# A change to a kernel

A Trainium2 kernel in raw Bass. Each change is traced through the code before it is run; then its result is given, and at the end why.

## The inputs

From the reference program:

~~~python
D_MODEL = 1024
BATCH = 1
SEQ = 256
DEPTH = 2
D_MIX = D_MODEL
N_MIXERS = 4
D_GROUP = D_MIX // N_MIXERS
HEADS_PER_MIXER = 4
HEAD_DIM = D_GROUP // HEADS_PER_MIXER
POOL_WINDOWS = (2, 4, 8, 16)
CONV_WIDTH = 3
CHUNK = 128
D_FF = 2816
D_IN = D_GROUP * 7
SPLITS = tuple(D_GROUP * i for i in (1, 2, 3, 4, 5, 6))
ALPHA = (2 * DEPTH) ** 0.25
BETA = (8 * DEPTH) ** -0.25
LN_EPS = 1e-5
kernel_name = "hybrid_headgroup_fourier_pool_conv_gmlp_encoder"
_drawn_inputs = setup_inputs
def setup_inputs(seed: int = 0) -> dict:
    key = jax.random.key(seed)
    ks = jax.random.split(key, 24)
    L = DEPTH
    def nrm(k, shape, scale):
        return jax.random.normal(k, shape, jnp.float32) * scale
    return {
        "x": nrm(ks[0], (BATCH, SEQ, D_MODEL), 1.0),
        "ffn1_w_gate": nrm(ks[1], (L, D_MODEL, D_FF), D_MODEL ** -0.5),
        "ffn1_w_up": nrm(ks[2], (L, D_MODEL, D_FF), D_MODEL ** -0.5),
        "ffn1_w_down": nrm(ks[3], (L, D_FF, D_MODEL), BETA * D_FF ** -0.5),
        "ln1_g": 1.0 + nrm(ks[4], (L, D_MODEL), 0.05),
        "ln1_b": nrm(ks[5], (L, D_MODEL), 0.02),
        "mix_w_in": nrm(ks[6], (L, D_MODEL, D_IN), D_MODEL ** -0.5),
        "pool_w": nrm(ks[7], (L, HEADS_PER_MIXER, HEAD_DIM, HEAD_DIM), HEAD_DIM ** -0.5),
        "pool_scale": 1.0 + nrm(ks[8], (L, D_GROUP), 0.1),
        "conv_w": nrm(ks[9], (L, CONV_WIDTH, D_GROUP), CONV_WIDTH ** -0.5),
        "gmlp_ln_g": 1.0 + nrm(ks[10], (L, D_GROUP), 0.05),
        "gmlp_ln_b": nrm(ks[11], (L, D_GROUP), 0.02),
        "gmlp_w_s": nrm(ks[12], (L, HEADS_PER_MIXER, CHUNK, CHUNK), CHUNK ** -0.5),
        "gmlp_b_s": 1.0 + nrm(ks[13], (L, HEADS_PER_MIXER, CHUNK), 0.02),
        "mix_w_out": nrm(ks[14], (L, D_MIX, D_MODEL), BETA * D_MIX ** -0.5),
        "ln2_g": 1.0 + nrm(ks[15], (L, D_MODEL), 0.05),
        "ln2_b": nrm(ks[16], (L, D_MODEL), 0.02),
        "ffn2_w_gate": nrm(ks[17], (L, D_MODEL, D_FF), D_MODEL ** -0.5),
        "ffn2_w_up": nrm(ks[18], (L, D_MODEL, D_FF), D_MODEL ** -0.5),
        "ffn2_w_down": nrm(ks[19], (L, D_FF, D_MODEL), BETA * D_FF ** -0.5),
        "ln3_g": 1.0 + nrm(ks[20], (L, D_MODEL), 0.05),
        "ln3_b": nrm(ks[21], (L, D_MODEL), 0.02),
    }
def setup_inputs(seed=0):
    import zlib
    import numpy as np
    out = dict(_drawn_inputs(seed))
    spreads = {}
    factors = {'pool_scale': 10.966, 'gmlp_ln_g': 17.499, 'gmlp_ln_b': 43.366, 'gmlp_b_s': 22.001}
    for name, (base, spread) in spreads.items():
        noise = np.random.default_rng([zlib.crc32(name.encode()), seed]).standard_normal(out[name].shape)
        drawn = base * np.exp(spread * noise) if base else spread * noise
        out[name] = __import__('jax').numpy.asarray(drawn.astype(out[name].dtype))
    for name, factor in factors.items():
        out[name] = (out[name] * factor).astype(out[name].dtype)
    return out
~~~

## The kernel

This version passes the check below. Parts that the changes do not touch are left out, as marked.

~~~python
from contextlib import ExitStack
import numpy as np
import concourse.bass as bass
from concourse import mybir
ALU = mybir.AluOpType
ACT = mybir.ActivationFunctionType
F32 = mybir.dt.float32
F32R = mybir.dt.float32r
P = 128
LAYERS = 2
SEQ = 256
D = 1024
DFF = 2816
GROUP = 256
HEADS = 4
HEAD = GROUP // HEADS
# ... lines 17 to 19 left out
LN_EPS = 1e-5
TT = SEQ // P
KT = D // P
HALF = D // 2
CT = GROUP // P
CHUNKS = DFF // P
W = 1024
MIX_PAIRS = 8
MIX_SINGLES = 6
PAIRS = 2 * CHUNKS + MIX_PAIRS
SINGLES = 2 * CHUNKS + MIX_SINGLES
FFN_PAIR0 = (0, CHUNKS + MIX_PAIRS)
FFN_SINGLE0 = (0, CHUNKS + MIX_SINGLES)
MIX_PAIR0 = CHUNKS
MIX_SINGLE0 = CHUNKS
LAST_SINGLE = (CHUNKS - 1, CHUNKS + MIX_SINGLES - 1, SINGLES - 1)
STAGES = 3
LN_COUNTS = 6
MIX_COUNTS = 21
def build(nc, x, ffn_pairs, ffn_singles, mix_pairs, mix_singles, ln_params, v_params, gate_bias,
          pool_w, small, spatial_w, ident_c, dft_channels, dft_tokens, pool_matrix, out):
    with ExitStack() as ctx:
        def sb(name, shape, dt=F32):
            return ctx.enter_context(nc.sbuf_tensor(name, shape, dt))
        def sem(name):
            return ctx.enter_context(nc.semaphore(name))
        raw_pair = sb("raw_pair", [P, 2, 2 * W])
        raw_single = sb("raw_single", [P, 2, W])
        hi_pair = sb("hi_pair", [P, 2, 2, W], F32R)
        lo_pair = sb("lo_pair", [P, 2, 2, W], F32R)
        hi_single = sb("hi_single", [P, 2, W], F32R)
        lo_single = sb("lo_single", [P, 2, W], F32R)
        x_tok = sb("x_tok", [P, TT, D])
        xT_hi = sb("xT_hi", [P, KT, SEQ], F32R)
        xT_lo = sb("xT_lo", [P, KT, SEQ], F32R)
        res = sb("res", [P, D])
        res_hi = sb("res_hi", [P, TT, D], F32R)
        res_lo = sb("res_lo", [P, TT, D], F32R)
        silu_g = sb("silu_g", [P, 2, SEQ])
        hid = sb("hid", [P, 2, SEQ])
        hid_hi = sb("hid_hi", [P, 2, SEQ], F32R)
# ... lines 61 to 69 stand in the diff
        bias_s = sb("bias_s", [P, CT, CHUNK])
        pool_bd = sb("pool_bd", [P, CT, P])
        chan = sb("chan", [P, 4 * CT])
        ws = sb("ws", [P, HEADS, CHUNK])
        ident = sb("ident", [P, P])
# ... lines 75 to 82 left out
        v_mid = sb("v_mid", [P, GROUP])
# ... lines 84 to 86 left out
        conv = sb("conv", [P, SEQ])
        mixed = sb("mixed", [P, CT, SEQ])
        y_full = sb("y_full", [P, CT, SEQ])
        yT_hi = sb("yT_hi", [P, KT, SEQ], F32R)
# ... lines 91 to 97 stand in the diff
        pair_used, single_used = sem("pair_used"), sem("single_used")
        x_landed = [sem(f"x_landed{t}") for t in range(TT)]
        x_ready = sem("x_ready")
        transposed = sem("transposed")
        xT_hi_ready, xT_lo_ready = sem("xT_hi_ready"), sem("xT_lo_ready")
        res_step, res_ready = sem("res_step"), sem("res_ready")
        silu_ready, hid_step, hid_ready = sem("silu_ready"), sem("hid_step"), sem("hid_ready")
        acc_done = sem("acc_done")
        ln_step, var_ready, std_ready = sem("ln_step"), sem("var_ready"), sem("std_ready")
        const_landed, ident_landed = sem("const_landed"), sem("ident_landed")
        ident_ready, bd_zeroed, pad_zeroed = sem("ident_ready"), sem("bd_zeroed"), sem("pad_zeroed")
        params_landed = sem("params_landed")
        mix_step = sem("mix_step")
        p_ready, aT_ready, y1_ready = sem("p_ready"), sem("aT_ready"), sem("y1_ready")
        v_var_ready, v_std_ready, v_ready = sem("v_var_ready"), sem("v_std_ready"), sem("v_ready")
        c_ready, z_ready = sem("c_ready"), sem("z_ready")
        dft1_done, pool_done, dft2_done = sem("dft1_done"), sem("pool_done"), sem("dft2_done")
        pooled_ready, pool_w_done, scaled_ready = sem("pooled_ready"), sem("pool_w_done"), sem("scaled_ready")
        spatial_done, mixed_ready = sem("spatial_done"), sem("mixed_ready")
        ya_hi_ready, ya_ready, yb_ready = sem("ya_hi_ready"), sem("ya_ready"), sem("yb_ready")
        yc_ready, yd_ready = sem("yc_ready"), sem("yd_ready")
        stored = sem("stored")
        dve_passed, pool_passed = sem("dve_passed"), sem("pool_passed")
        FREE_PAIR_TILES = 4
        FREE_SINGLES = 2
        PARAM_LOADS = 9
        CONST_LOADS = 3
        def pair_tiles(l, n, i=0):
            return (2 * PAIRS) * l + 2 * n + 4 * i
        def singles(l, n, i=0):
            return SINGLES * l + n + 2 * i
        def pair_loads(l, n, i=0):
            return (PAIRS // 2) * l + n // 2 + i
        def single_loads(l, n, i=0):
            return (SINGLES // 2) * l + n // 2 + i
        block = ctx.enter_context(nc.Block())
# ... lines 134 to 141 stand in the diff
            def ffn_pair(l, f, j, i=0):
                load_pair(l, FFN_PAIR0[f] + j, ffn_pairs[f, (l * CHUNKS + j) + 2 * i], i)
            def ffn_single(l, f, j, i=0):
                load_single(l, FFN_SINGLE0[f] + j, ffn_singles[f, (l * CHUNKS + j) + 2 * i], i)
            def mix_pair(l, g):
                load_pair(l, MIX_PAIR0 + g, mix_pairs[l * MIX_PAIRS + g])
            def mix_single(l, g):
                load_single(l, MIX_SINGLE0 + g, mix_singles[l * MIX_SINGLES + g])
            for t in range(TT):
                sp.dma_start(x_tok[:, t, :], x[t * P:(t + 1) * P, :]).then_inc(x_landed[t], 16)
# ... lines 152 to 185 left out
        def _(pool):
# ... lines 187 to 193 left out
            def residual(l, s):
                scale = ALPHA if s == 1 else 2 * ALPHA
                for t in range(TT):
                    n = TT * STAGES * l + TT * s + t
                    pool.wait_ge(x_ready, 2 * n + 2)
                    if t > 0:
                        pool.wait_ge(res_ready, n)
                    nc.gpsimd.sem_inc(pool_passed, 1)
                    nc.gpsimd.tensor_scalar(res[:, :], x_tok[:, t, :], scale, 0.0, ALU.mult, ALU.add)\
                        .then_inc(res_step, 1)
                    pool.wait_ge(res_step, 2 * n + 1)
                    nc.gpsimd.sem_inc(pool_passed, 1)
                    nc.gpsimd.tensor_scalar(res_hi[:, t, :], res[:, :], 1.0, 0.0, ALU.mult, ALU.add)\
                        .then_inc(res_step, 1)
                    pool.wait_ge(res_step, 2 * n + 2)
                    nc.gpsimd.tensor_tensor(res_lo[:, t, :], res[:, :], res_hi[:, t, :].bitcast(F32),
                                            ALU.subtract).then_inc(res_ready, 1)
            with pool.Fori(0, LAYERS) as l:
                residual(l, 0)
                pool.dma_start(ln[:, :, :], ln_params[l].partition_broadcast(P)).then_inc(params_landed, 16)
                pool.dma_start(vln[:, :, :], v_params[l].partition_broadcast(P)).then_inc(params_landed, 16)
                for hh in range(2):
                    at = slice(hh * HEAD, (hh + 1) * HEAD)
                    pool.dma_start(bias_s[at, :, :], gate_bias[l, hh].partition_broadcast(HEAD))\
                        .then_inc(params_landed, 16)
                    pool.dma_start(pool_bd[at, :, at], pool_w[l, hh]).then_inc(params_landed, 16)
                pool.dma_start(chan[:, :], small[l]).then_inc(params_landed, 16)
                pool.dma_start(ws[:, 0:2, :], spatial_w[l, :, 0:2, :]).then_inc(params_landed, 16)
                pool.dma_start(ws[:, 2:4, :], spatial_w[l, :, 2:4, :]).then_inc(params_landed, 16)
                residual(l, 1)
                residual(l, 2)
        @block.scalar
        def _(act):
# ... lines 227 to 234 stand in the diff
            def hi_of_single(l, n, i=0):
# ... lines 236 to 253 stand in the diff
                    .then_inc(silu_ready, 1)
            def ffn(l, f, after_20, after_21):
                def step(j, i=0):
                    silu(l, f, j, i)
                    hi_of_pair(l, FFN_PAIR0[f] + j + 2, i)
                    hi_of_single(l, FFN_SINGLE0[f] + j + 1, i)
                step(0)
                with act.Fori(0, 9) as i:
                    step(1, i)
                    step(2, i)
                step(19)
                silu(l, f, 20)
                after_20()
                silu(l, f, 21)
                after_21()
# ... lines 269 to 276 stand in the diff
                    hi_of_pair(l, MIX_PAIR0 + g)
                def mix_single(g):
                    hi_of_single(l, MIX_SINGLE0 + g)
                def into_mixer_20():
                    mix_pair(0)
# ... lines 282 to 293 stand in the diff
                for t in range(TT):
                    act.wait_ge(pair_used, pair_tiles(l, MIX_PAIR0 + 2) + FREE_PAIR_TILES)
# ... lines 296 to 302 stand in the diff
                act.wait_ge(pair_used, pair_tiles(l, MIX_PAIR0 + 4) + FREE_PAIR_TILES)
                copy(c_gate[:, :], work[:, 1, 0:SEQ]).then_inc(c_ready, 1)
                mix_pair(5)
                for t in range(TT):
                    act.wait_ge(dft1_done, TT * l + t + 1)
                    copy(y1[:, t, :], acc[:, TT + t, :]).then_inc(y1_ready, 1)
                mix_single(2)
                act.wait_ge(pair_used, pair_tiles(l, MIX_PAIR0 + 5) + FREE_PAIR_TILES)
                act.wait_ge(z_ready, CT * l + 1)
                copy(c_gate[:, :], work[:, 3, 0:SEQ]).then_inc(c_ready, 1)
# ... lines 313 to 318 left out
                copy(yT_hi[:, 0:2, :], acc[:, 1, :].rearrange("p (c n) -> p c n", c=CT))\
                    .then_inc(ya_hi_ready, 1)
                mix_pair(7)
                act.wait_ge(pool_w_done, l + 1)
                act.wait_ge(yc_ready, CT * l + CT)
                for c in range(CT):
                    nc.scalar.activation(y_full[:, c, :], work[:, 3, c * SEQ:(c + 1) * SEQ], ACT.Copy,
                                         scale=chan[:, c:c + 1]).then_inc(scaled_ready, 1)
                mix_single(4)
# ... lines 328 to 342 stand in the diff
                        .then_inc(lo_pair_ready, 1)
            def lo_of_single(l, n, i=0):
                dve.wait_ge(hi_single_ready, singles(l, n, i) + 1)
# ... lines 346 to 393 stand in the diff
                dve.wait_ge(silu_ready, n + 1)
                b = j % 2
                up = work[:, 2 * b + 1, 0:SEQ]
                nc.vector.tensor_tensor(hid[:, b, :], silu_g[:, b, :], up, ALU.mult).then_inc(hid_step, 1)
                dve.wait_ge(hid_step, 2 * n + 1)
                nc.vector.tensor_copy(hid_hi[:, b, :], hid[:, b, :]).then_inc(hid_step, 1)
# ... lines 400 to 406 stand in the diff
                    lo_of_single(l, FFN_SINGLE0[f] + j + 1, i)
                step(0)
                with dve.Fori(0, 9) as i:
                    step(1, i)
                    step(2, i)
# ... lines 412 to 417 stand in the diff
            nc.vector.sem_inc(lo_single_ready, FREE_SINGLES)
            for t in range(TT):
                dve.wait_ge(x_landed[t], 16)
# ... lines 421 to 428 stand in the diff
                    lo_of_pair(l, MIX_PAIR0 + g)
                def mix_single(g):
                    lo_of_single(l, MIX_SINGLE0 + g)
# ... lines 432 to 450 stand in the diff
                dve.wait_ge(pair_used, pair_tiles(l, MIX_PAIR0 + 2) + FREE_PAIR_TILES)
                for t in range(TT):
                    dve.wait_ge(p_ready, TT * l + t + 1)
# ... lines 454 to 465 stand in the diff
                def conv_group(c, h_at, b_at):
                    dve.wait_ge(c_ready, CT * l + c + 1)
                    nc.vector.tensor_tensor(z_pad[:, 1:SEQ + 1], c_gate[:, :], h_at, ALU.mult).then_inc(z_ready, 1)
# ... lines 469 to 471 left out
                    chain(nc.vector.tensor_scalar(conv[:, :], z_pad[:, 0:SEQ], w(0), None, ALU.mult))
                    for k in (1, 2):
                        chain(nc.vector.scalar_tensor_tensor(conv[:, :], z_pad[:, k:k + SEQ], w(k), conv[:, :],
                                                             ALU.mult, ALU.add))
                    dve.wait_ge(single_used, singles(l, MIX_SINGLE0 + c) + 1 + FREE_SINGLES)
                    chain(nc.vector.tensor_tensor(y_full[:, c, :], conv[:, :], b_at, ALU.mult))
                    chain(nc.vector.tensor_copy(yT_hi[:, 4 + c, :], y_full[:, c, :]))
                    nc.vector.tensor_tensor(yT_lo[:, 4 + c, :], y_full[:, c, :], yT_hi[:, 4 + c, :].bitcast(F32),
                                            ALU.subtract).then_inc(yc_ready, 1)
# ... lines 481 to 486 left out
                for c in range(CT):
                    last = nc.vector.tensor_tensor(
# ... lines 489 to 494 left out
                nc.vector.tensor_tensor(yT_lo[:, 0:2, :], acc[:, 1, :].rearrange("p (c n) -> p c n", c=CT),
                                        yT_hi[:, 0:2, :].bitcast(F32), ALU.subtract).then_inc(ya_ready, 1)
# ... lines 497 to 499 left out
                nc.vector.tensor_tensor(yT_lo[:, 2:4, :], y_full[:, :, :], yT_hi[:, 2:4, :].bitcast(F32),
                                        ALU.subtract).then_inc(yb_ready, 1)
                mix_single(4)
                dve.wait_ge(pair_used, pair_tiles(l, MIX_PAIR0 + 6) + FREE_PAIR_TILES)
                dve.wait_ge(mixed_ready, CT * (l + 1))
                dve.wait_ge(yb_ready, l + 1)
                chain(nc.vector.tensor_tensor(y_full[:, :, :], mixed[:, :, :],
                                              work[:, 1, :].rearrange("p (c n) -> p c n", c=CT), ALU.mult))
                chain(nc.vector.tensor_copy(yT_hi[:, 6:8, :], y_full[:, :, :]))
                nc.vector.tensor_tensor(yT_lo[:, 6:8, :], y_full[:, :, :], yT_hi[:, 6:8, :].bitcast(F32),
                                        ALU.subtract).then_inc(yd_ready, 1)
                assert count[0] == MIX_COUNTS, count
# ... lines 512 to 539 stand in the diff
                    for h in range(2):
                        cols = slice(h * HALF, (h + 1) * HALF)
                        nc.tensor.matmul(acc[:, 2 * t + h, :], ident_r[:, :], res_hi[:, t, cols],
                                         start=True, stop=False)
                        nc.tensor.matmul(acc[:, 2 * t + h, :], ident_r[:, :], res_lo[:, t, cols],
                                         start=False, stop=False)
            def channels_major(l, n, a, dst, i=0):
                pe.wait_ge(lo_pair_ready, pair_tiles(l, n, i) + a + 1 + FREE_PAIR_TILES)
                for k in range(KT):
                    at = slice(k * P, (k + 1) * P)
                    last = exact(dst, hi_pair[:, n % 2, a, at], lo_pair[:, n % 2, a, at],
# ... lines 551 to 606 stand in the diff
                    n = MIX_SINGLE0 + c
                    pe.wait_ge(lo_single_ready, singles(l, n) + 1 + FREE_SINGLES)
                    for k in range(KT):
                        at = slice(k * P, (k + 1) * P)
                        last = exact(work[:, 2, c * SEQ:(c + 1) * SEQ], hi_single[:, n % 2, at],
                                     lo_single[:, n % 2, at], xT_hi[:, k, :], xT_lo[:, k, :],
                                     k == 0, k == KT - 1)
                    last.then_inc(single_used, 1)
                channels_major(l, MIX_PAIR0 + 3, 0, work[:, 1, 0:SEQ])
# ... lines 616 to 619 left out
                for t in range(TT):
                    for c in range(CT):
                        last = nc.tensor.matmul(acc[:, TT + t, c * 2 * P:(c + 1) * 2 * P],
                                                aT[:, c, t * P:(t + 1) * P], dft_ch[:, :], start=True, stop=True)
                    last.then_inc(dft1_done, 1)
# ... lines 625 to 629 left out
                for g in range(HEADS):
                    dst = work[(g % 2) * HEAD:(g % 2 + 1) * HEAD, 0, (g // 2) * SEQ:(g // 2 + 1) * SEQ]
                    for t in range(TT):
                        last = nc.tensor.matmul(dst, p_tok[:, t, g * HEAD:(g + 1) * HEAD], pool_m[:, g, t, :],
# ... lines 634 to 637 left out
                for g in range(HEADS):
                    for t in range(TT):
                        col = (g // 2) * SEQ + t * P
                        dst = acc[(g % 2) * HEAD:(g % 2 + 1) * HEAD, 0, col:col + P]
                        last = nc.tensor.matmul(dst, v_tok[:, t, g * HEAD:(g + 1) * HEAD], ws[:, g, :],
# ... lines 643 to 645 left out
                for c in range(CT):
                    for t in range(TT):
                        for part in range(2):
                            col = c * 2 * P + part * P
                            last = nc.tensor.matmul(acc[:, 1, c * SEQ:(c + 1) * SEQ], y1[:, t, col:col + P],
                                                    dft_tok[:, part, t, :], start=(t == 0 and part == 0),
                                                    stop=(t == TT - 1 and part == 1))
                last.then_inc(dft2_done, 1)
# ... lines 654 to 658 left out
                for c in range(CT):
                    last = nc.tensor.matmul(work[:, 3, c * SEQ:(c + 1) * SEQ], pool_bd[:, c, :],
                                            pooled[:, c, :], start=True, stop=True)
                last.then_inc(pool_w_done, 1)
                pe.wait_ge(mixed_ready, CT * (l + 1))
                pe.wait_ge(ya_ready, l + 1)
                residual(l, 1)
                def out_pair(g, k0):
# ... lines 667 to 689 stand in the diff
    ang = 2 * np.pi * np.outer(n, n) / HEAD
    ch = np.zeros((P, 2, 2, HEAD))
    for hh in range(2):
# ... lines 693 to 759 left out
~~~

## The check

Each version is built for the chip and then run in the instruction-level simulator with its race detector on. The run must end, and the outputs must be finite and agree with the reference within bounds. A version can fail by a data race, a semaphore race, a deadlock, NaN or inf, wrong values, a read of memory that it has not written, or a refusal by the build. The simulator fills memory that was never written with NaN and refuses most reads of bytes that still belong to an earlier tile.

## Change 1, to the kernel above

~~~diff
--- before.py
+++ after.py
@@ -61,9 +61,9 @@
         hid_lo = sb("hid_lo", [P, 2, SEQ], F32R)
         centred = sb("centred", [P, 2, HALF])
         stats = sb("stats", [P, 2, 6])
-        mean_var = sb("mean_var", [P, 2])
-        var_eps = sb("var_eps", [P, 1])
-        std = sb("std", [P, 1])
+        mean_var = sb("mean_var", [P, TT, 2])
+        var_eps = sb("var_eps", [P, TT])
+        std = sb("std", [P, TT])
         rstd = sb("rstd", [P, 1])
         ln = sb("ln", [P, 2 * STAGES, D])
         vln = sb("vln", [P, 2, GROUP])
@@ -91,7 +91,7 @@
         yT_lo = sb("yT_lo", [P, KT, SEQ], F32R)
         acc = ctx.enter_context(nc.psum_tensor("acc", [P, 2 * TT, HALF], F32))
         work = ctx.enter_context(nc.psum_tensor("work", [P, 4, HALF], F32))
-        pair_landed = [sem(f"pair_landed{i}") for i in range(2)]
+        pair_landed = [[sem(f"pair_landed{i}{a}") for a in range(2)] for i in range(2)]
         single_landed = [sem(f"single_landed{i}") for i in range(2)]
         hi_pair_ready, hi_single_ready = sem("hi_pair_ready"), sem("hi_single_ready")
         lo_pair_ready, lo_single_ready = sem("lo_pair_ready"), sem("lo_single_ready")
@@ -134,8 +134,10 @@
         @block.sync
         def _(sp):
             def load_pair(l, n, src, i=0):
-                sp.wait_ge(lo_pair_ready, pair_tiles(l, n, i) - 2 + FREE_PAIR_TILES)
-                sp.dma_start(raw_pair[:, n % 2, :], src).then_inc(pair_landed[n % 2], 16)
+                for a in range(2):
+                    sp.wait_ge(lo_pair_ready, pair_tiles(l, n, i) - 3 + a + FREE_PAIR_TILES)
+                    sp.dma_start(raw_pair[:, n % 2, a * W:(a + 1) * W], src[:, a * W:(a + 1) * W])\
+                        .then_inc(pair_landed[n % 2][a], 16)
             def load_single(l, n, src, i=0):
                 sp.wait_ge(lo_single_ready, singles(l, n, i) - 1 + FREE_SINGLES)
                 sp.dma_start(raw_single[:, n % 2, :], src).then_inc(single_landed[n % 2], 16)
@@ -227,8 +229,8 @@
             def copy(dst, src):
                 return nc.scalar.activation(dst, src, ACT.Copy)
             def hi_of_pair(l, n, i=0):
-                act.wait_ge(pair_landed[n % 2], 16 * pair_loads(l, n, i) + 16)
                 for a in range(2):
+                    act.wait_ge(pair_landed[n % 2][a], 16 * pair_loads(l, n, i) + 16)
                     act.wait_ge(pair_used, pair_tiles(l, n, i) - 3 + a + FREE_PAIR_TILES)
                     copy(hi_pair[:, n % 2, a, :], raw_pair[:, n % 2, a * W:(a + 1) * W])\
                         .then_inc(hi_pair_ready, 1)
@@ -236,18 +238,20 @@
                 act.wait_ge(single_landed[n % 2], 16 * single_loads(l, n, i) + 16)
                 act.wait_ge(single_used, singles(l, n, i) - 1 + FREE_SINGLES)
                 copy(hi_single[:, n % 2, :], raw_single[:, n % 2, :]).then_inc(hi_single_ready, 1)
-            def spread(l, s):
-                for t in range(TT):
-                    for h in range(2):
-                        n = 2 * TT * STAGES * l + 2 * TT * s + 2 * t + h
-                        act.wait_ge(transposed, n + 1)
-                        copy(xT_hi[:, 4 * h:4 * h + 4, t * P:(t + 1) * P],
-                             work[:, 2 * t + h, :].rearrange("p (k n) -> p k n", k=4)).then_inc(xT_hi_ready, 1)
-            def norm(l, s):
-                for t in range(TT):
-                    n = TT * STAGES * l + TT * s + t
-                    act.wait_ge(var_ready, n + 1)
-                    nc.scalar.activation(std[:, :], var_eps[:, :], ACT.Sqrt).then_inc(std_ready, 1)
+            def spread(l, s, t):
+                for h in range(2):
+                    n = 2 * TT * STAGES * l + 2 * TT * s + 2 * t + h
+                    act.wait_ge(transposed, n + 1)
+                    copy(xT_hi[:, 4 * h:4 * h + 4, t * P:(t + 1) * P],
+                         acc[:, 2 * t + h, :].rearrange("p (k n) -> p k n", k=4)).then_inc(xT_hi_ready, 1)
+            def deviation(l, s, t):
+                act.wait_ge(var_ready, TT * STAGES * l + TT * s + t + 1)
+                nc.scalar.activation(std[:, t:t + 1], var_eps[:, t:t + 1], ACT.Sqrt).then_inc(std_ready, 1)
+            def between_stages(l, s):
+                deviation(l, s, 0)
+                spread(l, s + 1, 0)
+                deviation(l, s, 1)
+                spread(l, s + 1, 1)
             def silu(l, f, j, i=0):
                 act.wait_ge(pair_used, pair_tiles(l, FFN_PAIR0[f] + j, i) + 1 + FREE_PAIR_TILES)
                 nc.scalar.activation(silu_g[:, j % 2, :], work[:, 2 * (j % 2), 0:SEQ], ACT.Silu)\
@@ -269,8 +273,9 @@
             act.wait_ge(ident_landed, 16)
             copy(ident_r[:, :], ident[:, :]).then_inc(ident_ready, 1)
             with act.Fori(0, LAYERS) as l:
-                spread(l, 0)
+                spread(l, 0, 0)
                 hi_of_pair(l, 0)
+                spread(l, 0, 1)
                 hi_of_pair(l, 1)
                 hi_of_single(l, 0)
                 def mix_pair(g):
@@ -282,12 +287,11 @@
                     hi_of_single(l, CHUNKS - 1)
                 def into_mixer_21():
                     mix_pair(1)
-                    mix_single(0)
                 def to_end_20():
                     hi_of_single(l, FFN_SINGLE0[1] + CHUNKS - 1)
                 ffn(l, 0, into_mixer_20, into_mixer_21)
-                norm(l, 0)
-                spread(l, 1)
+                between_stages(l, 0)
+                mix_single(0)
                 mix_single(1)
                 mix_pair(2)
                 mix_pair(3)
@@ -296,7 +300,8 @@
                     copy(p_tok[:, t, :], acc[:, t, 0:GROUP]).then_inc(p_ready, 1)
                 for t in range(TT):
                     act.wait_ge(v_var_ready, TT * l + t + 1)
-                    nc.scalar.activation(std[:, :], var_eps[:, :], ACT.Sqrt).then_inc(v_std_ready, 1)
+                    nc.scalar.activation(std[:, t:t + 1], var_eps[:, t:t + 1], ACT.Sqrt)\
+                        .then_inc(v_std_ready, 1)
                 act.wait_ge(pair_used, pair_tiles(l, MIX_PAIR0 + 3) + FREE_PAIR_TILES)
                 copy(aT[:, :, :], work[:, 0, :].rearrange("p (c n) -> p c n", c=CT)).then_inc(aT_ready, 1)
                 mix_pair(4)
@@ -328,15 +333,15 @@
                 mix_single(5)
                 hi_of_pair(l, FFN_PAIR0[1])
                 hi_of_pair(l, FFN_PAIR0[1] + 1)
+                between_stages(l, 1)
                 hi_of_single(l, FFN_SINGLE0[1])
-                norm(l, 1)
-                spread(l, 2)
                 ffn(l, 1, to_end_20, lambda: None)
-                norm(l, 2)
+                for t in range(TT):
+                    deviation(l, 2, t)
         @block.vector
         def _(dve):
-            def lo_of_pair(l, n, i=0):
-                for a in range(2):
+            def lo_of_pair(l, n, i=0, tiles=(0, 1)):
+                for a in tiles:
                     dve.wait_ge(hi_pair_ready, pair_tiles(l, n, i) + a + 1)
                     nc.vector.tensor_tensor(lo_pair[:, n % 2, a, :], raw_pair[:, n % 2, a * W:(a + 1) * W],
                                             hi_pair[:, n % 2, a, :].bitcast(F32), ALU.subtract)\
@@ -346,48 +351,54 @@
                 nc.vector.tensor_tensor(lo_single[:, n % 2, :], raw_single[:, n % 2, :],
                                         hi_single[:, n % 2, :].bitcast(F32), ALU.subtract)\
                     .then_inc(lo_single_ready, 1)
-            def spread(l, s):
-                for t in range(TT):
-                    for h in range(2):
-                        n = 2 * TT * STAGES * l + 2 * TT * s + 2 * t + h
-                        dve.wait_ge(xT_hi_ready, n + 1)
-                        at = (slice(None), slice(4 * h, 4 * h + 4), slice(t * P, (t + 1) * P))
-                        nc.vector.tensor_tensor(xT_lo[at],
-                                                work[:, 2 * t + h, :].rearrange("p (k n) -> p k n", k=4),
-                                                xT_hi[at].bitcast(F32), ALU.subtract).then_inc(xT_lo_ready, 1)
-            def norm(l, s):
-                eps = LN_EPS if s == 1 else 4 * LN_EPS
-                for t in range(TT):
-                    n = TT * STAGES * l + TT * s + t
-                    step = LN_COUNTS * n
-                    if t == 0:
-                        dve.wait_ge(acc_done, STAGES * l + s + 1)
-                    else:
-                        dve.wait_ge(single_used, singles(l, LAST_SINGLE[s]) + 1 + FREE_SINGLES)
-                    for h in range(2):
-                        nc.vector.bn_stats(stats[:, h, :], acc[:, 2 * t + h, :]).then_inc(ln_step, 1)
-                    dve.wait_ge(ln_step, step + 2)
-                    nc.vector.sem_inc(dve_passed, 1)
-                    nc.vector.bn_aggr(mean_var[:, :], stats[:, :, :].rearrange("p a b -> p (a b)"))\
+            def spread(l, s, t):
+                for h in range(2):
+                    dve.wait_ge(xT_hi_ready, 2 * TT * STAGES * l + 2 * TT * s + 2 * t + h + 1)
+                    at = (slice(None), slice(4 * h, 4 * h + 4), slice(t * P, (t + 1) * P))
+                    nc.vector.tensor_tensor(xT_lo[at],
+                                            acc[:, 2 * t + h, :].rearrange("p (k n) -> p k n", k=4),
+                                            xT_hi[at].bitcast(F32), ALU.subtract).then_inc(xT_lo_ready, 1)
+            def norm_stats(l, s, t):
+                step = LN_COUNTS * (TT * STAGES * l + TT * s + t)
+                if t == 0:
+                    dve.wait_ge(acc_done, STAGES * l + s + 1)
+                else:
+                    dve.wait_ge(single_used, singles(l, LAST_SINGLE[s]) + 1 + FREE_SINGLES)
+                for h in range(2):
+                    nc.vector.bn_stats(stats[:, h, :], acc[:, 2 * t + h, :]).then_inc(ln_step, 1)
+                dve.wait_ge(ln_step, step + 2)
+                nc.vector.sem_inc(dve_passed, 1)
+                nc.vector.bn_aggr(mean_var[:, t, :], stats[:, :, :].rearrange("p a b -> p (a b)"))\
+                    .then_inc(ln_step, 1)
+                dve.wait_ge(ln_step, step + 3)
+                nc.vector.tensor_scalar_add(var_eps[:, t:t + 1], mean_var[:, t, 1:2],
+                                            LN_EPS if s == 1 else 4 * LN_EPS).then_inc(var_ready, 1)
+            def norm_apply(l, s, t):
+                n = TT * STAGES * l + TT * s + t
+                step = LN_COUNTS * n
+                if s == 0 and t == 0:
+                    dve.wait_ge(params_landed, 16 * PARAM_LOADS * (l + 1))
+                for h in range(2):
+                    cols = slice(h * HALF, (h + 1) * HALF)
+                    nc.vector.scalar_tensor_tensor(centred[:, h, :], acc[:, 2 * t + h, :], mean_var[:, t, 0:1],
+                                                   ln[:, 2 * s, cols], ALU.subtract, ALU.mult)\
                         .then_inc(ln_step, 1)
-                    dve.wait_ge(ln_step, step + 3)
-                    nc.vector.tensor_scalar_add(var_eps[:, :], mean_var[:, 1:2], eps).then_inc(var_ready, 1)
-                    if s == 0 and t == 0:
-                        dve.wait_ge(params_landed, 16 * PARAM_LOADS * (l + 1))
-                    for h in range(2):
-                        cols = slice(h * HALF, (h + 1) * HALF)
-                        nc.vector.scalar_tensor_tensor(centred[:, h, :], acc[:, 2 * t + h, :], mean_var[:, 0:1],
-                                                       ln[:, 2 * s, cols], ALU.subtract, ALU.mult)\
-                            .then_inc(ln_step, 1)
-                        if h == 0:
-                            dve.wait_ge(std_ready, n + 1)
-                            nc.vector.reciprocal(rstd[:, :], std[:, :]).then_inc(ln_step, 1)
-                    for h in range(2):
-                        cols = slice(h * HALF, (h + 1) * HALF)
-                        dve.wait_ge(ln_step, step + 6)
-                        nc.vector.scalar_tensor_tensor(x_tok[:, t, cols], centred[:, h, :], rstd[:, :],
-                                                       ln[:, 2 * s + 1, cols], ALU.mult, ALU.add)\
-                            .then_inc(x_ready, 1)
+                    if h == 0:
+                        dve.wait_ge(std_ready, n + 1)
+                        nc.vector.reciprocal(rstd[:, :], std[:, t:t + 1]).then_inc(ln_step, 1)
+                for h in range(2):
+                    cols = slice(h * HALF, (h + 1) * HALF)
+                    dve.wait_ge(ln_step, step + 6)
+                    nc.vector.scalar_tensor_tensor(x_tok[:, t, cols], centred[:, h, :], rstd[:, :],
+                                                   ln[:, 2 * s + 1, cols], ALU.mult, ALU.add)\
+                        .then_inc(x_ready, 1)
+            def between_stages(l, s):
+                norm_stats(l, s, 0)
+                norm_apply(l, s, 0)
+                norm_stats(l, s, 1)
+                spread(l, s + 1, 0)
+                norm_apply(l, s, 1)
+                spread(l, s + 1, 1)
             def hidden(l, f, j, i=0):
                 n = 2 * CHUNKS * l + CHUNKS * f + j + 2 * i
                 dve.wait_ge(pair_used, pair_tiles(l, FFN_PAIR0[f] + j, i) + 2 + FREE_PAIR_TILES)
@@ -400,7 +411,7 @@
                 dve.wait_ge(hid_step, 2 * n + 2)
                 nc.vector.tensor_tensor(hid_lo[:, b, :], hid[:, b, :], hid_hi[:, b, :].bitcast(F32),
                                         ALU.subtract).then_inc(hid_ready, 1)
-            def ffn(l, f, after_20, after_21):
+            def ffn(l, f, after_20, before_21, after_21):
                 def step(j, i=0):
                     hidden(l, f, j, i)
                     lo_of_pair(l, FFN_PAIR0[f] + j + 2, i)
@@ -412,6 +423,7 @@
                 step(19)
                 hidden(l, f, 20)
                 after_20()
+                before_21()
                 hidden(l, f, 21)
                 after_21()
             nc.vector.sem_inc(lo_pair_ready, FREE_PAIR_TILES)
@@ -421,8 +433,9 @@
                 nc.vector.sem_inc(x_ready, 2)
             dve.wait_ge(pad_zeroed, 1)
             with dve.Fori(0, LAYERS) as l:
-                spread(l, 0)
+                spread(l, 0, 0)
                 lo_of_pair(l, 0)
+                spread(l, 0, 1)
                 lo_of_pair(l, 1)
                 lo_of_single(l, 0)
                 def mix_pair(g):
@@ -432,19 +445,20 @@
                 def into_mixer_20():
                     mix_pair(0)
                     lo_of_single(l, CHUNKS - 1)
+                def before_21():
+                    lo_of_pair(l, MIX_PAIR0 + 1, tiles=(0,))
                 def into_mixer_21():
-                    mix_pair(1)
-                    mix_single(0)
+                    lo_of_pair(l, MIX_PAIR0 + 1, tiles=(1,))
                 def to_end_20():
                     lo_of_single(l, FFN_SINGLE0[1] + CHUNKS - 1)
-                ffn(l, 0, into_mixer_20, into_mixer_21)
-                norm(l, 0)
-                spread(l, 1)
+                ffn(l, 0, into_mixer_20, before_21, into_mixer_21)
+                between_stages(l, 0)
                 count = [0]
                 def chain(ins):
                     count[0] += 1
                     ins.then_inc(mix_step, 1)
                     dve.wait_ge(mix_step, MIX_COUNTS * l + count[0])
+                mix_single(0)
                 mix_single(1)
                 mix_pair(2)
                 mix_pair(3)
@@ -454,12 +468,13 @@
                     v = acc[:, t, GROUP:2 * GROUP]
                     chain(nc.vector.bn_stats(stats[:, 0, :], v))
                     nc.vector.sem_inc(dve_passed, 1)
-                    chain(nc.vector.bn_aggr(mean_var[:, :], stats[:, 0, :]))
-                    nc.vector.tensor_scalar_add(var_eps[:, :], mean_var[:, 1:2], LN_EPS).then_inc(v_var_ready, 1)
-                    chain(nc.vector.scalar_tensor_tensor(v_mid[:, :], v, mean_var[:, 0:1], vln[:, 0, :],
+                    chain(nc.vector.bn_aggr(mean_var[:, t, :], stats[:, 0, :]))
+                    nc.vector.tensor_scalar_add(var_eps[:, t:t + 1], mean_var[:, t, 1:2], LN_EPS)\
+                        .then_inc(v_var_ready, 1)
+                    chain(nc.vector.scalar_tensor_tensor(v_mid[:, :], v, mean_var[:, t, 0:1], vln[:, 0, :],
                                                          ALU.subtract, ALU.mult))
                     dve.wait_ge(v_std_ready, TT * l + t + 1)
-                    chain(nc.vector.reciprocal(rstd[:, :], std[:, :]))
+                    chain(nc.vector.reciprocal(rstd[:, :], std[:, t:t + 1]))
                     nc.vector.scalar_tensor_tensor(v_tok[:, t, :], v_mid[:, :], rstd[:, :], vln[:, 1, :],
                                                    ALU.mult, ALU.add).then_inc(v_ready, 1)
                 mix_pair(4)
@@ -512,28 +527,29 @@
                 mix_single(5)
                 lo_of_pair(l, FFN_PAIR0[1])
                 lo_of_pair(l, FFN_PAIR0[1] + 1)
+                between_stages(l, 1)
                 lo_of_single(l, FFN_SINGLE0[1])
-                norm(l, 1)
-                spread(l, 2)
-                ffn(l, 1, to_end_20, lambda: None)
-                norm(l, 2)
+                ffn(l, 1, to_end_20, lambda: None, lambda: None)
+                for t in range(TT):
+                    norm_stats(l, 2, t)
+                    norm_apply(l, 2, t)
         @block.tensor
         def _(pe):
             def exact(dst, w_hi, w_lo, m_hi, m_lo, first, last):
                 nc.tensor.matmul(dst, w_hi, m_hi, start=first, stop=False)
                 nc.tensor.matmul(dst, w_hi, m_lo, start=False, stop=False)
                 return nc.tensor.matmul(dst, w_lo, m_hi, start=False, stop=last)
-            def spread(l, s):
-                for t in range(TT):
-                    for h in range(2):
-                        n = 2 * TT * STAGES * l + 2 * TT * s + 2 * t + h
-                        pe.wait_ge(x_ready, n + 1)
-                        for k in range(4):
-                            col = h * HALF + k * P
-                            last = nc.tensor.transpose(work[:, 2 * t + h, k * P:(k + 1) * P],
-                                                       x_tok[:, t, col:col + P], ident[:, :])
-                        last.then_inc(transposed, 1)
-                pe.wait_ge(xT_lo_ready, 2 * TT * STAGES * l + 2 * TT * (s + 1))
+            def transpose_x(l, s, t):
+                for h in range(2):
+                    n = 2 * TT * STAGES * l + 2 * TT * s + 2 * t + h
+                    pe.wait_ge(x_ready, n + 1)
+                    for k in range(4):
+                        col = h * HALF + k * P
+                        last = nc.tensor.transpose(acc[:, 2 * t + h, k * P:(k + 1) * P],
+                                                   x_tok[:, t, col:col + P], ident[:, :])
+                    last.then_inc(transposed, 1)
+            def spread_done(l, s, t):
+                pe.wait_ge(xT_lo_ready, 2 * TT * STAGES * l + 2 * TT * s + 2 * (t + 1))
             def residual(l, s):
                 for t in range(TT):
                     pe.wait_ge(res_ready, TT * STAGES * l + TT * s + t + 1)
@@ -551,56 +567,93 @@
                                  xT_hi[:, k, :], xT_lo[:, k, :], k == 0, k == KT - 1)
                 last.then_inc(pair_used, 1)
             def gate_up(l, f, j, i=0):
-                channels_major(l, FFN_PAIR0[f] + j, 0, work[:, 2 * (j % 2), 0:SEQ], i)
-                channels_major(l, FFN_PAIR0[f] + j, 1, work[:, 2 * (j % 2) + 1, 0:SEQ], i)
-            def down(l, f, j, i=0, final=False):
+                for a in range(2):
+                    channels_major(l, FFN_PAIR0[f] + j, a, work[:, 2 * (j % 2) + a, 0:SEQ], i)
+            def half_tile(l, n, a, t, dst):
+                pe.wait_ge(lo_pair_ready, pair_tiles(l, n) + a + 1 + FREE_PAIR_TILES)
+                toks = slice(t * P, (t + 1) * P)
+                for k in range(KT):
+                    at = slice(k * P, (k + 1) * P)
+                    last = exact(dst[:, toks], hi_pair[:, n % 2, a, at], lo_pair[:, n % 2, a, at],
+                                 xT_hi[:, k, toks], xT_lo[:, k, toks], k == 0, k == KT - 1)
+                if t == TT - 1:
+                    last.then_inc(pair_used, 1)
+            def first_chunks(l, f):
+                s, tiles = 2 * f, [(j, a) for j in range(2) for a in range(2)]
+                transpose_x(l, s, 0)
+                spread_done(l, s, 0)
+                for t in range(TT):
+                    for j, a in tiles:
+                        if t == 0 and (j, a) == tiles[-1]:
+                            transpose_x(l, s, 1)
+                        half_tile(l, FFN_PAIR0[f] + j, a, t, work[:, 2 * j + a, 0:SEQ])
+                    if t == 0:
+                        spread_done(l, s, 1)
+            def down(l, f, j, i=0):
                 n = FFN_SINGLE0[f] + j
                 pe.wait_ge(lo_single_ready, singles(l, n, i) + 1 + FREE_SINGLES)
                 pe.wait_ge(hid_ready, 2 * CHUNKS * l + CHUNKS * f + j + 2 * i + 1)
-                to_output(n % 2, hid_hi[:, j % 2, :], hid_lo[:, j % 2, :], hi_single[:, n % 2, :],
-                          lo_single[:, n % 2, :], final).then_inc(single_used, 1)
-            def to_output(b, y_hi, y_lo, w_hi, w_lo, final):
-                for t in range(TT):
-                    toks = slice(t * P, (t + 1) * P)
-                    for h in range(2):
-                        cols = slice(h * HALF, (h + 1) * HALF)
-                        last = exact(acc[:, 2 * t + h, :], y_hi[:, toks], y_lo[:, toks], w_hi[:, cols],
-                                     w_lo[:, cols], False, final)
-                    if final and t == 0:
+                for t in range(TT):
+                    last = to_output(t, hid_hi[:, j % 2, :], hid_lo[:, j % 2, :], hi_single[:, n % 2, :],
+                                     lo_single[:, n % 2, :], False)
+                last.then_inc(single_used, 1)
+            def last_downs(l, f):
+                for t in range(TT):
+                    for j in (CHUNKS - 2, CHUNKS - 1):
+                        n = FFN_SINGLE0[f] + j
+                        if t == 0:
+                            pe.wait_ge(lo_single_ready, singles(l, n) + 1 + FREE_SINGLES)
+                            pe.wait_ge(hid_ready, 2 * CHUNKS * l + CHUNKS * f + j + 1)
+                        last = to_output(t, hid_hi[:, j % 2, :], hid_lo[:, j % 2, :], hi_single[:, n % 2, :],
+                                         lo_single[:, n % 2, :], j == CHUNKS - 1)
+                        if t == TT - 1:
+                            last.then_inc(single_used, 1)
+                    if t == 0:
                         last.then_inc(acc_done, 1)
+            def to_output(t, y_hi, y_lo, w_hi, w_lo, final):
+                toks = slice(t * P, (t + 1) * P)
+                for h in range(2):
+                    cols = slice(h * HALF, (h + 1) * HALF)
+                    last = exact(acc[:, 2 * t + h, :], y_hi[:, toks], y_lo[:, toks], w_hi[:, cols],
+                                 w_lo[:, cols], False, final)
                 return last
             def ffn(l, f):
-                s = 2 * f
-                gate_up(l, f, 0)
-                gate_up(l, f, 1)
-                residual(l, s)
+                first_chunks(l, f)
+                residual(l, 2 * f)
                 down(l, f, 0)
-                with pe.Fori(0, (CHUNKS - 2) // 2) as i:
+                with pe.Fori(0, (CHUNKS - 4) // 2) as i:
                     for j in (2, 3):
                         gate_up(l, f, j, i)
                         down(l, f, j - 1, i)
-                down(l, f, CHUNKS - 1, final=True)
+                gate_up(l, f, CHUNKS - 2)
+                down(l, f, CHUNKS - 3)
+                gate_up(l, f, CHUNKS - 1)
+                last_downs(l, f)
             nc.tensor.sem_inc(pair_used, FREE_PAIR_TILES)
             nc.tensor.sem_inc(single_used, FREE_SINGLES)
             pe.wait_ge(ident_landed, 16)
             pe.wait_ge(ident_ready, 1)
             with pe.Fori(0, LAYERS) as l:
-                spread(l, 0)
                 ffn(l, 0)
-                spread(l, 1)
-                for g in range(2):
-                    n = MIX_PAIR0 + g
-                    for a in range(2):
+                transpose_x(l, 1, 0)
+                spread_done(l, 1, 0)
+                for t in range(TT):
+                    toks = slice(t * P, (t + 1) * P)
+                    for g, a in ((0, 0), (0, 1), (1, 0), (1, 1)):
+                        if t == 0 and (g, a) == (1, 1):
+                            transpose_x(l, 1, 1)
+                        n = MIX_PAIR0 + g
                         pe.wait_ge(lo_pair_ready, pair_tiles(l, n) + a + 1 + FREE_PAIR_TILES)
-                        for t in range(TT):
-                            toks = slice(t * P, (t + 1) * P)
-                            for kk in range(2):
-                                k = 4 * g + 2 * a + kk
-                                at = slice(kk * HALF, (kk + 1) * HALF)
-                                last = exact(acc[:, t, :], xT_hi[:, k, toks], xT_lo[:, k, toks],
-                                             hi_pair[:, n % 2, a, at], lo_pair[:, n % 2, a, at],
-                                             k == 0, k == KT - 1)
-                        last.then_inc(pair_used, 1)
+                        for kk in range(2):
+                            k = 4 * g + 2 * a + kk
+                            at = slice(kk * HALF, (kk + 1) * HALF)
+                            last = exact(acc[:, t, :], xT_hi[:, k, toks], xT_lo[:, k, toks],
+                                         hi_pair[:, n % 2, a, at], lo_pair[:, n % 2, a, at],
+                                         k == 0, k == KT - 1)
+                        if t == TT - 1:
+                            last.then_inc(pair_used, 1)
+                    if t == 0:
+                        spread_done(l, 1, 1)
                 for c in range(CT):
                     channels_major(l, MIX_PAIR0 + 2, c, work[:, 0, c * SEQ:(c + 1) * SEQ])
                 def gate_b(c):
@@ -667,23 +720,30 @@
                     n = MIX_PAIR0 + g
                     for a in range(2):
                         pe.wait_ge(lo_pair_ready, pair_tiles(l, n) + a + 1 + FREE_PAIR_TILES)
-                        to_output(0, yT_hi[:, k0 + a, :], yT_lo[:, k0 + a, :], hi_pair[:, n % 2, a, :],
-                                  lo_pair[:, n % 2, a, :], False).then_inc(pair_used, 1)
-                def out_single(g, k, final=False):
+                        for t in range(TT):
+                            last = to_output(t, yT_hi[:, k0 + a, :], yT_lo[:, k0 + a, :],
+                                             hi_pair[:, n % 2, a, :], lo_pair[:, n % 2, a, :], False)
+                        last.then_inc(pair_used, 1)
+                def out_single(g, k, t, final=False):
                     n = MIX_SINGLE0 + g
                     pe.wait_ge(lo_single_ready, singles(l, n) + 1 + FREE_SINGLES)
-                    to_output(0, yT_hi[:, k, :], yT_lo[:, k, :], hi_single[:, n % 2, :],
-                              lo_single[:, n % 2, :], final).then_inc(single_used, 1)
+                    last = to_output(t, yT_hi[:, k, :], yT_lo[:, k, :], hi_single[:, n % 2, :],
+                                     lo_single[:, n % 2, :], final)
+                    if t == TT - 1:
+                        last.then_inc(single_used, 1)
+                    return last
                 out_pair(6, 0)
                 pe.wait_ge(yc_ready, CT * (l + 1))
-                out_single(2, 4)
-                out_single(3, 5)
+                for g, k in ((2, 4), (3, 5)):
+                    for t in range(TT):
+                        out_single(g, k, t)
                 pe.wait_ge(yb_ready, l + 1)
                 out_pair(7, 2)
                 pe.wait_ge(yd_ready, l + 1)
-                out_single(4, 6)
-                out_single(5, 7, final=True)
-                spread(l, 2)
+                out_single(4, 6, 0)
+                out_single(5, 7, 0, final=True).then_inc(acc_done, 1)
+                out_single(4, 6, 1)
+                out_single(5, 7, 1, final=True)
                 ffn(l, 1)
 def constants():
     n = np.arange(HEAD)
~~~

### Trace

1. The diff, hunk by hunk.
- `mean_var`, `var_eps` and `std` gain a `TT` dimension, a few bytes per partition.
- `pair_landed` becomes one semaphore per slot and half. `load_pair` issues two DMAs with separate waits, and `hi_of_pair` waits per half.
- Scalar: `spread` and `norm` become per-`t` `spread`, `deviation` and `between_stages`, and the source of `spread` moves from `work` to `acc`. At the layer head, `spread(l, 0, 1)` now stands between `hi_of_pair(l, 0)` and `hi_of_pair(l, 1)`. `mix_single(0)` moves after the stage change.
- Vector: `lo_of_pair` takes `tiles`, `norm` splits into `norm_stats` and `norm_apply`, and `before_21` is added. The layer head has the same interleaving as scalar.
- Tensor: `transpose_x` targets `acc`. `half_tile`, `first_chunks` and `last_downs` are new, `to_output` takes `t`, and `acc_done` is incremented elsewhere. The mixer's first projection runs t-outer, with the second transpose placed before its fourth tile.

2. Half loads. The wait is `pair_tiles(l, n, i) - 3 + a + FREE_PAIR_TILES`. For n=0 it is 1+a and for n=1 it is 3+a, both met by the initial 4. For n=2 it is 5+a, which is 4 plus lo tiles (0,0) up to (0,a). So half a of slot 0 is overwritten only after lo of that half, and that lo itself followed the hi copy through `hi_pair_ready`. Could two DMAs be in flight on one landed semaphore? The second load of a slot half waits on a lo that followed the landed wait of the first, so only one is outstanding. The Trainium skill asks for one semaphore per in-flight slot, and that holds here.

3. Transposes in `acc`. For s=1, t=0, do the transposes into banks 0 and 1 follow every reader? `transpose_x` waits `x_ready >= n + 1`. The writes to `x_tok` that raise it follow `dve.wait_ge(ln_step, step + 6)`, which covers both `centred` reads of `acc[:, 2*t+h]`. The count works: 4 initial increments, then 4 per stage, against n = 12l + 4s + 2t + h. The old bank readers are closed by that wait.

4. Layer head, l=0, f=0, executed by hand. The starting values are `lo_pair_ready` = 4, `pair_used` = 4, `transposed` = 0 and `xT_hi_ready` = 0.
- Tensor, `first_chunks(0, 0)`: `transpose_x(l, 0, 0)` waits `x_ready` 1 and 2, met by the initial increments, and raises `transposed` to 2. `spread_done(l, 0, 0)` waits `xT_lo_ready >= 2`.
- Scalar: `spread(l, 0, 0)` waits `transposed` 1 and 2, and raises `xT_hi_ready` to 2.
- Vector: `spread(l, 0, 0)` raises `xT_lo_ready` to 2. Tensor continues.
- Scalar: `hi_of_pair(l, 0)` raises `hi_pair_ready` to 2. Vector: `lo_of_pair(l, 0)` raises `lo_pair_ready` to 6.

5. Does the tensor queue issue the second transpose before the others need it? Its tile list is `[(0,0), (0,1), (1,0), (1,1)]`, and the test is `if t == 0 and (j, a) == tiles[-1]: transpose_x(l, s, 1)`. So the transpose for t=1 stands after `half_tile` for (1,0).
- (0,0) waits `lo_pair_ready >= 0+0+1+4` = 5: met by 6.
- (0,1) waits 6: met.
- (1,0) uses n=1 and `pair_tiles(0, 1)` = 2, so it waits 2+0+1+4 = 7. The value is 6.

6. Who can raise `lo_pair_ready` to 7? Only `lo_of_pair(l, 1)` on vector, with a=0. In front of it vector stands in `spread(l, 0, 1)`, waiting `xT_hi_ready >= 2*1 + 0 + 1` = 3. That count comes from scalar's `spread(l, 0, 1)`, whose first wait is `transposed >= 3`. `transposed` is raised only by `transpose_x`, and its third increment is in `transpose_x(l, 0, 1)`, queued behind the wait for 7. The cycle is tensor (7 on `lo_pair_ready`), vector (3 on `xT_hi_ready`), scalar (3 on `transposed`), tensor. Scalar's `hi_of_pair(l, 1)` is also behind its blocked wait, so `hi_pair_ready` stays at 2 as well.

7. Could a queue pass its own wait? The skill's PSUM page describes the scalar and vector queues as strict FIFO, and the tensor engine pulls only weight loads ahead, with matmuls in program order. The transposes are matmuls behind the waiting one. Could an omitted line add credit? The initial increment `nc.vector.sem_inc(lo_pair_ready, FREE_PAIR_TILES)` is the 4 already in the sum, and the lines of the three layer heads are printed. The parts left out of the sync and pool queues come from the passing version, where an extra `transposed` or `lo_pair_ready` credit would have broken its exact counts. The cycle stands.

8. The same pattern at the other two stage changes. In the mixer, tile (1,0) comes from `before_21`, which vector runs before `hidden(l, f, 21)` and `between_stages(l, 0)`, so it is ready before the transpose of t=1 is needed. Its hi copy stands after silu 21 on scalar and waits `pair_used` 47 for n=23, reached when tile 0 of pair 21 is used; silu 21 itself depends only on the gate tile, so nothing circles there. For f=1, both `lo_of_pair(l, FFN_PAIR0[1])` and the next pair precede `between_stages(l, 1)`. Only stage 0 has pair 1 behind `spread(l, 0, 1)`.

9. Bits in `half_tile`. For t=1 the start flag clears the whole bank's bits while columns 0 to 127 hold the finished t=0 result. The skill says only bits are cleared, not data, and no later matmul of that group adds to t=0 columns. The data survives, and `pair_used` is raised only at t=1, so readers arrive after both halves.

10. Chunk pipeline. The loop now runs 9 trips: `gate_up` 2 to 19 and `down` 1 to 18. Then come gate 20, down 19, gate 21, and the last two downs. Gate 20 overwrites `work` banks 0 and 1 after down 18 has waited for `hid_ready` of chunk 18; gate 21 follows down 19 likewise. `acc_done` is raised once per stage at t=0.

11. Anything earlier than the stall? Before it, only two transposes into banks 0 and 1, their copies, pair 0's split and the residual's start run. Scalar and vector reads of one bank are ordered by `xT_hi_ready`, and pool's `res` work touches SBUF only. `mean_var[:, t, :]` and the other new slices are not yet reached. No race is seen among these accesses.

12. Weighing. The cycle of step 6 needs no particular timing: it occurs in the first layer, before any matmul of pair 1, on every schedule. The forecast is that the run stops with tensor, scalar and vector each waiting on the next, ahead of any numeric comparison.

Verdict before the run: it deadlocks (chance of passing: 2 in 100).

### Result

The version deadlocked.

~~~text
DeadlockException: Deadlock detected!
simulate(): machine quiescent with 42 timeline(s) still parked — deadlock:
  core 0 I-1391: parked on SemWait { wait: SyncWait { sync_type: semaphore, id: 116, ant_name: Some("xT_hi_ready"), wait_mode: sem_ge_reg, wait_value: None, wait_reg: Some("DVE_tmp_1388") }, receive_overhead_ns: 7 }
  core 0 I-2306: parked on SemWait { wait: SyncWait { sync_type: semaphore, id: 108, ant_name: Some("lo_pair_ready"), wait_mode: sem_ge_reg, wait_value: None, wait_reg: Some("PE_tmp_2303") }, receive_overhead_ns: 29 }
~~~

## Trying a fix

Step 6 found this cycle. The message shows I-2306 parked on lo_pair_ready (PE_tmp_2303) and I-1391 on xT_hi_ready (DVE_tmp_1388), without values; the other entries are cut. Pair 1 must be split before spread(l, 0, 1) on both scalar and vector.

~~~diff
--- before.py
+++ after.py
@@ -276,6 +276,6 @@
                 spread(l, 0, 0)
                 hi_of_pair(l, 0)
+                hi_of_pair(l, 1)
                 spread(l, 0, 1)
-                hi_of_pair(l, 1)
                 hi_of_single(l, 0)
                 def mix_pair(g):
@@ -436,6 +436,6 @@
                 spread(l, 0, 0)
                 lo_of_pair(l, 0)
+                lo_of_pair(l, 1)
                 spread(l, 0, 1)
-                lo_of_pair(l, 1)
                 lo_of_single(l, 0)
                 def mix_pair(g):
~~~

Pair 1 now raises lo_pair_ready to 7 and 8 without the second transpose, so tensor can reach transpose_x(l, 0, 1). Its hi copies need pair_used 3 and 4 in layer 0, which the initial 4 meets; in layer 1 the finished tiles of layer 0 meet them. No count or buffer changes. The remaining risk is a race or PSUM fault further on that the stall hid, or a left-out load order in sync. Chance of passing: 85 in 100.

The patched version passed the check.

The run confirms the cure at the layer head, though the patched version was not run on a chip. "Pair 1 must be split before spread(l, 0, 1)" is too strong: with the heads unchanged, `transpose_x(l, s, 1)` ahead of `half_tile` (1, 0) also breaks the cycle. The patch gives up overlap: `spread(l, 0, 1)` now stands behind pair 1's split on scalar and vector. Neither hunk was tested alone.

## Why change 1 failed

The rule comes from the code, with in-order queues from the Trainium skill's PSUM page: a tile awaited ahead of a transpose has to be produced ahead of any wait for that transpose, on each queue that feeds it. In the earlier kernel all of stage 0's transposes and `spread(l, 0)` came before any of the layer's pair work on the three queues. A chip would hang too, since no increment can arrive (not run).

The trace in hindsight. Steps 5 and 6 decided it.

Step 11 is false where it says that before the stall "only two transposes into banks 0 and 1, their copies, pair 0's split and the residual's start run". By step 5's own counts (0,0) and (0,1) are met, so 2 × 8 × 3 = 48 matmuls also run, and the transposes are 2 × 4 = 8. Nor does pool stop at the residual's start: its `x_ready` waits for 2 and 4 are met by the initial increments, so by the printed lines all of `residual(l, 0)` runs and the layer's 9 parameter loads can be issued.

Step 7's denial of an extra credit rested partly on left-out lines; the result settles that none broke the cycle. The patched version keeps the transposes in `acc`, the half tiles and the per-half loads, so the closures in steps 2, 3 and 9 stand within the check.

To carry over. When a change moves one engine's step between two tiles of a pipeline, list the same steps in queue order on every engine that feeds it, and count whether the tile awaited ahead of the moved step is produced before the others wait for that step.
